# A change to a kernel

A Trainium2 kernel in Tile. Each change is traced through the code before it is run; then its result is given, and at the end why.

## The inputs

From the reference program:

~~~python
D_MODEL = 1024
BATCH = 1
SEQ = 512
DEPTH = 2
S5_WIDTH = D_MODEL // 2
S5_GROUP = 16
S5_GROUPS = S5_WIDTH // S5_GROUP
S5_STATE = 64
DT_MIN = 1e-3
DT_MAX = 1e-1
SB_WIDTH = D_MODEL - S5_WIDTH
SB_HEAD_DIM = 64
SB_HEADS = SB_WIDTH // SB_HEAD_DIM
SB_BLOCK = 128
EVEN_IN = S5_WIDTH + 3 * SB_WIDTH
CONV_WIDTH = D_MODEL
CONV_SIZE = 31
FFN_HIDDEN = 4 * D_MODEL
N_EVEN = (DEPTH + 1) // 2
N_ODD = DEPTH // 2
DEEPNORM_ALPHA = (2 * DEPTH) ** 0.25
DEEPNORM_BETA = (8 * DEPTH) ** -0.25
LN_EPS = 1e-5
kernel_name = "s5_stickbreak_conformer_deepnorm_hybrid"
~~~

## The kernel

This version passes the check below.

~~~python
import math
from contextlib import ExitStack
import concourse.bass as bass
import concourse.tile as tile
from concourse import mybir
from concourse.masks import make_identity
from concourse._compat import with_exitstack
F32 = mybir.dt.float32
F32R = mybir.dt.float32r
I32 = mybir.dt.int32
AF = mybir.ActivationFunctionType
ALU = mybir.AluOpType
PSUM = bass.MemoryType.PSUM
P = 128
T = 512
H = 256
D = 1024
KT = D // P
ALPHA = 4.0 ** 0.25
EPS = 1e-5
MAGIC = 12582912.0
LOG2E = 1.4426950408889634
LN2HI = 0.693359375
LN2LO = -2.12194440e-4
INV2PI = 0.15915494309189535
C1 = 6.28125
C2 = 0.0019350051879882812
C3 = 3.0199159819e-07
TWOPI = 6.2831850
GELU_C = 0.7978845608028654
GELU_A = 0.044715
CONV = 31
PE_TAPS = 8
FFN_BLOCKS = (8, 8, 8, 4, 4)
class Weights:
    def __init__(self, tc, ahead):
        self.tc, self.nc, self.ahead = tc, tc.nc, ahead
        self.slots, self.units, self.raw = [], [], None
        self.done, self.got, self.chunk, self.ready = 0, 0, {}, {}
    def add_slots(self, pool, n):
        self.slots += [(pool, len(self.slots) + i) for i in range(n)]
    def prep_to(self, n):
        with self.tc.high_priority():
            self._prep(n)
    def _prep(self, n):
        nc = self.nc
        while self.done < min(n, len(self.units)):
            key, src, nk, ncol, off, width = self.units[self.done]
            if key not in self.chunk:
                raw = self.raw.tile([P, nk, width], F32, tag="raw", name=f"raw{self.done}", bufs=2)
                nc.sync.dma_start(raw, src)
                self.chunk[key] = raw
            raw = self.chunk[key][:, :, off : off + ncol]
            pool, s = self.slots[self.done % len(self.slots)]
            hi = pool.tile([P, nk, ncol], F32R, tag=f"whi{s}", name=f"whi{self.done}", bufs=1)
            lo = pool.tile([P, nk, ncol], F32R, tag=f"wlo{s}", name=f"wlo{self.done}", bufs=1)
            nc.scalar.copy(hi, raw)
            nc.vector.tensor_sub(lo, raw, hi.bitcast(F32))
            self.ready[self.done] = (hi, lo)
            self.done += 1
    def next(self):
        self.prep_to(self.got + 1 + self.ahead)
        r = self.ready.pop(self.got)
        self.got += 1
        return r
def units_of(name, w, k0, nk, cols, width):
    ncol = 1024 // nk
    out = []
    for c in cols:
        base = c // width * width
        src = w[k0 * P : (k0 + nk) * P, base : base + width].rearrange("(k p) n -> p k n", p=P)
        out.append(((name, k0, base), src, nk, ncol, c - base, width))
    return out
SET = {AF.Sin: "trig_and_small", AF.Exp: "natural_log_exp_and_others", AF.Ln: "natural_log_exp_and_others",
       AF.Tanh: "sigmoid_and_others", AF.Sigmoid: "sigmoid_and_others", AF.Silu: "silu_and_others"}
NOSYNC = mybir.DependencyInfo(mybir.DependencyClass.NoSync, mybir.DependencyReason.DATA)
class Act:
    def __init__(self, tc):
        self.tc, self.nc, self.cur, self.load, self.run = tc, tc.nc, None, None, []
    def __call__(self, out, in_, func, **kw):
        want = SET.get(func)
        if want is None:
            return self.nc.scalar.activation(out, in_, func, **kw)
        if want != self.cur:
            load = self.nc.scalar.preload_act_table_set(want).ins
            for name in self.run:
                self.tc.add_manual_dep(load, name, NOSYNC, reason="table set")
            self.cur, self.load, self.run = want, load, []
        ins = self.nc.scalar.activation(out, in_, func, **kw).ins
        self.tc.add_manual_dep(ins, self.load.name, NOSYNC, reason="table set")
        self.run.append(ins.name)
@with_exitstack
def kernel_body(ctx: ExitStack, tc: tile.TileContext, a: dict, out: bass.AP):
    nc = tc.nc
    act = Act(tc)
    V, S, G, PE = nc.vector, nc.scalar, nc.gpsimd, nc.tensor
    cst = ctx.enter_context(tc.tile_pool(name="cst", bufs=1))
    pgp = ctx.enter_context(tc.tile_pool(name="pgp", bufs=1))
    def const(shape, name, dt=F32):
        return cst.tile(shape, dt, tag=name, name=name)
    def page(name, dt=F32R):
        return pgp.tile([P, T], dt, tag="pg", name=name, bufs=24)
    X = [const([P, T], f"X{j}") for j in range(KT)]
    ident = const([P, P], "ident")
    make_identity(nc, ident)
    cf = const([P, P], "cf")
    ones = const([P, P], "ones", F32R)
    negs = const([P, P], "negs", F32R)
    tri = const([P, P], "tri", F32R)
    V.memset(cf, 1.0 / D)
    V.tensor_copy(ones, cf)
    V.memset(cf, -1.0)
    V.tensor_copy(negs, cf)
    G.affine_select(cf, cf, pattern=[[-1, P]], compare_op=ALU.is_ge, fill=0.0, base=0, channel_multiplier=1)
    V.tensor_copy(tri, cf)
    cb = const([P, 2], "cb")
    V.memset(cb[:, 0:1], EPS)
    V.memset(cb[:, 1:2], math.pi / 2)
    eps_c, hpi_c = cb[:, 0:1], cb[:, 1:2]
    vecs = ["mix_b_in", "s5_b_glu", "mix_b_out", "ln1_g", "ln1_b", "ln2_g", "ln2_b", "ffn_b1", "ffn_b2",
            "conv_b_pw1", "conv_b_dw", "conv_ln_g", "conv_ln_b", "conv_b_pw2"]
    vrow, nrow = {}, 0
    for n in vecs:
        vrow[n] = nrow
        nrow += a[n].shape[0] * a[n].shape[1] // P
    PV = const([P, nrow], "PV")
    bq8 = const([P, 4], "bq8")
    wdw = const([P, KT, CONV], "wdw")
    def pv(n, i):
        return PV[:, vrow[n] + i : vrow[n] + i + 1]
    def split(hi, lo, src, eng=None):
        S.copy(hi, src)
        (eng or V).tensor_sub(lo, src, hi.bitcast(F32))
    def gemm(ps, w, ksl, xs, c0, c1, start=True, stop=True):
        hi, lo = w
        n = len(xs)
        for k in range(n):
            xh, xl = xs[k]
            for i, (u, v) in enumerate(((hi, xh), (hi, xl), (lo, xh))):
                PE.matmul(ps[:, c0:c1], u[:, k, ksl], v[:, c0:c1],
                          start=start and k == 0 and i == 0, stop=stop and k == n - 1 and i == 2)
    wpool = ctx.enter_context(tc.tile_pool(name="mw", bufs=1))
    mix = ExitStack()
    mps = mix.enter_context(tc.tile_pool(name="mps", bufs=2, space=PSUM))
    att = mix.enter_context(tc.tile_pool(name="att", bufs=2))
    s5 = mix.enter_context(tc.tile_pool(name="s5", bufs=1))
    w_in, w_glu, w_out = a["mix_w_in"][0], a["s5_w_glu"][0], a["mix_w_out"][0]
    units = units_of("u", w_in, 0, 8, range(0, 512, 128), 128)
    for p in range(4):
        for s in range(1, 4):
            units += units_of("qkv", w_in, 0, 8, [512 * s + 128 * p], 128)
    for j in range(2):
        units += units_of("glu", w_glu, 0, 4, [256 * j], 256)
        units += units_of("glu", w_glu, 0, 4, [512 + 256 * j], 256)
    units += units_of("mo", w_out, 0, 4, range(0, D, 256), 256)
    def psum(tag, name, bufs):
        return mps.tile([P, T], F32, tag=tag, name=name, bufs=bufs)
    def mm(name):
        return psum("mm", name, 2)
    def zz(name):
        return psum("z", name, 3)
    def s5ps(name):
        return psum("s5", name, 2)
    nat = s5.tile([96, P], F32, tag="nat", name="nat")
    V.memset(nat, 0.0)
    S.dma_start(nat[0:16, :], a["s5_lambda_re"][0].rearrange("(r g) n -> r (g n)", g=2))
    S.dma_start(nat[16:32, :], a["s5_lambda_im"][0].rearrange("(r g) n -> r (g n)", g=2))
    nsm = s5.tile([96, 34], F32, tag="nsm", name="nsm")
    S.dma_start(nsm[32:48, 0:2], a["s5_log_dt"][0].rearrange("(r g) -> r g", g=2))
    S.dma_start(nsm[64:80, 0:32], a["s5_d"][0].rearrange("(r f) -> r f", f=32))
    V.tensor_copy(nat[32:48].rearrange("r (g n) -> r g n", g=2), nsm[32:48, 0:2].unsqueeze(2).broadcast_to([16, 2, 64]))
    V.tensor_copy(nat[64:80].rearrange("r (t f) -> r t f", t=4), nsm[64:80, 0:32].unsqueeze(1).broadcast_to([16, 4, 32]))
    Braw = s5.tile([P, 2, 16, 16], F32, tag="Braw", name="Braw")
    Craw = [s5.tile([P, 4, P], F32, tag="sp", name=f"Craw{i}", bufs=6) for i in range(2)]
    for i, n in enumerate(("re", "im")):
        S.dma_start(Braw[:, i], a[f"s5_b_{n}"][0].rearrange("(r g) n q -> (g n) r q", g=2))
        csrc = a[f"s5_c_{n}"][0].rearrange("(i g) p n -> (g p) i n", i=4)
        for h in range(2):
            S.dma_start(Craw[i][:, :, h * 64 : (h + 1) * 64], csrc)
    xin = []
    with tc.high_priority():
        for j in range(KT):
            xt = att.tile([P, 4, P], F32, tag="spt" if j % 2 else "wt", name=f"xin{j}", bufs=3)
            nc.sync.dma_start(xt, a["x"][0][:, P * j : P * (j + 1)].rearrange("(b p) f -> p b f", p=P))
            xin.append(xt)
    W = Weights(tc, 2)
    W.add_slots(wpool, 3)
    W.raw, W.units = s5, units
    W.prep_to(2)
    rows = s5.tile([P, 2, P], F32, tag="sp", name="rows", bufs=6)
    V.memset(rows, 0.0)
    for n in vecs:
        src = a[n].rearrange("a (r f) -> (a r) f", f=P)
        r0, m = vrow[n], a[n].shape[0] * a[n].shape[1] // P
        done = 0
        while done < m:
            half, at = divmod(r0 + done, P)
            c = min(m - done, P - at)
            S.dma_start(rows[at : at + c, half, :], src[done : done + c])
            done += c
    parp = zz("parp")
    PE.transpose(parp[:, :96], nat, ident[:96, :96])
    par = s5.tile([P, 96], F32, tag="par", name="par")
    V.tensor_copy(par, parp[:, :96])
    xs = []
    for j in range(KT):
        ps = (mm if j % 2 else s5ps)(f"xT{j}")
        for b in range(4):
            PE.transpose(ps[:, b * P : (b + 1) * P], xin[j][:, b, :], ident)
        xh, xl = page(f"x0h{j}"), page(f"x0l{j}")
        split(xh, xl, ps)
        S.mul(X[j], ps, ALPHA)
        xs.append((xh, xl))
    LR, LI, LDT, DD = par[:, 0:16], par[:, 16:32], par[:, 32:48], par[:, 64:80]
    Cd = s5.tile([P, 2, 16, 16], F32, tag="Cd", name="Cd")
    for i in range(2):
        cp = zz(f"cp{i}")
        for b in range(4):
            PE.transpose(cp[:, b * P : (b + 1) * P], Craw[i][:, b, :], ident)
        cv = cp.rearrange("p (r g q) -> p r g q", g=2, q=16)
        for h in range(2):
            hp = slice(h * 64, h * 64 + 64)
            V.tensor_copy(Cd[hp, i], cv[hp, :, h, :])
    cnt = [0]
    def small(w=16, dt=F32):
        cnt[0] += 1
        return s5.tile([P, w], dt, tag=f"sm{cnt[0]}", name=f"sm{cnt[0]}")
    def ts(o, x, s1, s2, op0, op1):
        V.tensor_scalar(o, x, s1, s2, op0=op0, op1=op1)
        return o
    def tt(o, x, y, op):
        V.tensor_tensor(o, x, y, op=op)
        return o
    def stt(o, x, s, y, op0, op1):
        V.scalar_tensor_tensor(o, x, s, y, op0=op0, op1=op1)
        return o
    def exps(x):
        xc = ts(small(), x, -87.0, 88.0, ALU.max, ALU.min)
        k = ts(small(), xc, LOG2E, MAGIC, ALU.mult, ALU.add)
        ts(k, k, MAGIC, None, ALU.subtract, ALU.bypass)
        r = stt(small(), k, -LN2HI, xc, ALU.mult, ALU.add)
        stt(r, k, -LN2LO, r, ALU.mult, ALU.add)
        s = ts(small(), r, 1.0 / math.factorial(8), None, ALU.mult, ALU.bypass)
        for n in range(7, 0, -1):
            stt(s, s, 1.0 / math.factorial(n), r, ALU.add, ALU.mult)
        ki = ts(small(16, I32), k, 127.0, 8388608.0, ALU.add, ALU.mult)
        p2 = ki.bitcast(F32)
        e = stt(small(), s, 1.0, p2, ALU.add, ALU.mult)
        m = tt(small(), s, p2, ALU.mult)
        em1 = stt(small(), p2, -1.0, m, ALU.add, ALU.add)
        return e, em1
    ts(LR, LR, -1e-4, None, ALU.min, ALU.bypass)
    dt, _ = exps(LDT)
    er, em1 = exps(tt(small(), LR, dt, ALU.mult))
    th = tt(small(), LI, dt, ALU.mult)
    kk = ts(small(), th, INV2PI, MAGIC, ALU.mult, ALU.add)
    ts(kk, kk, MAGIC, None, ALU.subtract, ALU.bypass)
    for c in (C1, C2, C3):
        stt(th, kk, -c, th, ALU.mult, ALU.add)
    sn, cs, ab = small(), small(), small()
    act(sn, th, AF.Sin, scale=0.5)
    act(ab, th, AF.Abs)
    act(cs, ab, AF.Sin, bias=hpi_c, scale=-0.5)
    t1 = tt(small(), er, sn, ALU.mult)
    mi = stt(small(), t1, 2.0, cs, ALU.mult, ALU.mult)
    tt(t1, t1, sn, ALU.mult)
    mr = stt(small(), t1, -2.0, em1, ALU.mult, ALU.add)
    d2, t2 = small(), small()
    tt(d2, LR, LR, ALU.mult)
    tt(t2, LI, LI, ALU.mult)
    tt(d2, d2, t2, ALU.add)
    V.reciprocal(d2, d2)
    cr, ci = small(), small()
    tt(cr, mr, LR, ALU.mult)
    tt(t2, mi, LI, ALU.mult)
    tt(cr, cr, t2, ALU.add)
    tt(cr, cr, d2, ALU.mult)
    tt(ci, mi, LR, ALU.mult)
    tt(t2, mr, LI, ALU.mult)
    tt(ci, ci, t2, ALU.subtract)
    tt(ci, ci, d2, ALU.mult)
    PW = s5.tile([P, 2, 5, 16], F32, tag="PW", name="PW")
    V.memset(PW[:, 0, 0, :], 1.0)
    V.memset(PW[:, 1, 0, :], 0.0)
    ts(PW[:, 0, 1, :], mr, 1.0, None, ALU.add, ALU.bypass)
    V.tensor_copy(PW[:, 1, 1, :], mi)
    def cmul(oR, oI, xR, xI, yR, yI, shape):
        m = [s5.tile(shape, F32, tag=f"cm{len(shape)}{i}", name="cm") for i in range(2)]
        tt(m[0], xR, yR, ALU.mult)
        tt(m[1], xI, yI, ALU.mult)
        oR(m[0], m[1])
        tt(m[0], xR, yI, ALU.mult)
        tt(m[1], xI, yR, ALU.mult)
        oI(m[0], m[1])
    def sub_to(o):
        return lambda x, y: tt(o, x, y, ALU.subtract)
    def add_to(o):
        return lambda x, y: tt(o, x, y, ALU.add)
    for k in (2, 3, 4):
        h = 1 if k < 4 else 2
        cmul(sub_to(PW[:, 0, k, :]), add_to(PW[:, 1, k, :]), PW[:, 0, k - h, :], PW[:, 1, k - h, :],
             PW[:, 0, h, :], PW[:, 1, h, :], [P, 16])
    EE = s5.tile([P, 2, 4, 16], F32, tag="EE", name="EE")
    crb, cib = cr.unsqueeze(1).broadcast_to([P, 4, 16]), ci.unsqueeze(1).broadcast_to([P, 4, 16])
    def rev(o, op):
        def f(x, y):
            for k in range(4):
                tt(o[:, 3 - k, :], x[:, k, :], y[:, k, :], op)
        return f
    cmul(rev(EE[:, 0], ALU.subtract), rev(EE[:, 1], ALU.add), PW[:, 0, 0:4, :], PW[:, 1, 0:4, :], crb, cib, [P, 4, 16])
    r4, u4, uh, ul = small(), small(), small(), small()
    tt(r4, er, er, ALU.mult)
    tt(r4, r4, r4, ALU.mult)
    ts(u4, th, 4.0 * INV2PI, None, ALU.mult, ALU.bypass)
    ts(kk, u4, MAGIC, MAGIC, ALU.add, ALU.subtract)
    tt(u4, u4, kk, ALU.subtract)
    ts(uh, u4, 4096.0, MAGIC, ALU.mult, ALU.add)
    ts(uh, uh, MAGIC, 1.0 / 4096.0, ALU.subtract, ALU.mult)
    tt(ul, u4, uh, ALU.subtract)
    cii = s5.tile([P, P], I32, tag="cii", name="cii")
    G.iota(cii, pattern=[[1, P]], base=0, channel_multiplier=0)
    cix = s5.tile([P, P], F32, tag="cix", name="cix")
    V.tensor_copy(cix, cii)
    def q4(x, q):
        return x[:, 4 * q : 4 * q + 4]
    def spage(name, tag="sp", bufs=6):
        return s5.tile([P, 4, P], F32, tag=tag, name=name, bufs=bufs)
    tabs = []
    for q in range(4):
        fa, fb, fr = spage(f"fa{q}"), spage(f"fb{q}"), spage(f"fr{q}")
        cb4 = cix.unsqueeze(1).broadcast_to([P, 4, P])
        V.tensor_tensor(fa, cb4, q4(uh, q).unsqueeze(2).broadcast_to([P, 4, P]), op=ALU.mult)
        V.tensor_tensor(fb, cb4, q4(ul, q).unsqueeze(2).broadcast_to([P, 4, P]), op=ALU.mult)
        ts(fr, fa, MAGIC, MAGIC, ALU.add, ALU.subtract)
        V.tensor_tensor(fa, fa, fr, op=ALU.subtract)
        V.tensor_tensor(fa, fa, fb, op=ALU.add)
        ts(fr, fa, MAGIC, MAGIC, ALU.add, ALU.subtract)
        V.tensor_tensor(fa, fa, fr, op=ALU.subtract)
        tc_, ts_ = spage(f"tc{q}", "tabc", 4), spage(f"ts{q}", "tabs", 4)
        act(ts_, fa, AF.Sin, scale=TWOPI)
        act(fb, fa, AF.Abs)
        act(tc_, fb, AF.Sin, bias=hpi_c, scale=-TWOPI)
        tabs.append((tc_, ts_))
    Gx = s5.tile([P, 2, 4, 4, 2, 16], F32, tag="Gx", name="Gx")
    Cx = s5.tile([P, 2, 4, 5, 2, 16], F32, tag="Cx", name="Cx")
    Tx = s5.tile([P, 4, P], F32, tag="Tx", name="Tx")
    Sx = s5.tile([P, 2, 4, P], F32, tag="Sx", name="Sx")
    for t_ in (Gx, Cx, Tx, Sx):
        V.memset(t_, 0.0)
    U = s5.tile([P, 16, P], F32, tag="U", name="U")
    vv = []
    def halves(o, op, neg=False):
        def f(x, y):
            for h in range(2):
                hp = slice(h * 64, h * 64 + 64)
                dst = o[hp, :, :, h, :]
                if neg:
                    stt(dst, x[hp], -1.0, y[hp], ALU.mult, op)
                else:
                    tt(dst, x[hp], y[hp], op)
        return f
    def s5_quarter(q):
        bR, bI = (q4(Braw[:, i], q).unsqueeze(2).broadcast_to([P, 4, 4, 16]) for i in range(2))
        eR, eI = (EE[:, i, :, 4 * q : 4 * q + 4].rearrange("p t r -> p r t").unsqueeze(3).broadcast_to([P, 4, 4, 16])
                  for i in range(2))
        cmul(halves(Gx[:, 0], ALU.subtract), halves(Gx[:, 1], ALU.add), eR, eI, bR, bI, [P, 4, 4, 16])
        cR, cI = (q4(Cd[:, i], q).unsqueeze(2).broadcast_to([P, 4, 5, 16]) for i in range(2))
        pR, pI = (PW[:, i, :, 4 * q : 4 * q + 4].rearrange("p t r -> p r t").unsqueeze(3).broadcast_to([P, 4, 5, 16])
                  for i in range(2))
        cmul(halves(Cx[:, 0], ALU.subtract), halves(Cx[:, 1], ALU.subtract, True), pR, pI, cR, cI, [P, 4, 5, 16])
        gt = []
        for i in range(2):
            gp = s5ps(f"gp{q}{i}")
            for r in range(4):
                PE.transpose(gp[:, r * P : (r + 1) * P], Gx[:, i, r].rearrange("p t g q -> p (t g q)"), ident)
            g_ = spage(f"gt{q}{i}", f"gt{i}", 1)
            S.copy(g_, gp.rearrange("p (r c) -> p r c", r=4))
            gt.append(g_)
        tp = s5ps(f"tp{q}")
        for r in range(4):
            for t in range(4):
                for i in range(2):
                    PE.matmul(tp[32 * t : 32 * t + 32, r * P + 32 * t : (r + 1) * P],
                              Gx[:, i, r, 3].rearrange("p g q -> p (g q)"),
                              Cx[:, i, r, 0 : 4 - t].rearrange("p t g q -> p (t g q)"),
                              start=i == 0, stop=i == 1, tile_position=(0, 32 * t))
        tpv = tp.rearrange("p (r c) -> p r c", r=4)
        for t in range(4):
            pp = slice(32 * t, 32 * t + 32)
            V.tensor_copy(Tx[pp, :, 32 * t :], tpv[pp, :, 32 * t :])
        co, si = tabs[q]
        vR, vI = s5ps(f"vR{q}"), s5ps(f"vI{q}")
        for r in range(4):
            PE.matmul(vR[:, r * P : (r + 1) * P], gt[0][:, r], U[:, 4 * q + r], start=True, stop=True)
        for r in range(4):
            PE.matmul(vI[:, r * P : (r + 1) * P], gt[1][:, r], U[:, 4 * q + r], start=True, stop=True)
        vRv, vIv = (x.rearrange("p (r c) -> p r c", r=4) for x in (vR, vI))
        m1, m2, m3, m4 = (spage(f"m{k}{q}") for k in range(4))
        tt(m1, vRv, co, ALU.mult)
        tt(m4, vRv, si, ALU.mult)
        tt(m2, vIv, si, ALU.mult)
        tt(m3, vIv, co, ALU.mult)
        G.tensor_tensor(m1, m1, m2, op=ALU.add)
        G.tensor_tensor(m3, m3, m4, op=ALU.subtract)
        for r in range(4):
            rb = r4[:, 4 * q + r : 4 * q + r + 1].broadcast_to([P, P])
            V.tensor_tensor_scan(m2[:, r], rb, m1[:, r], 0.0, op0=ALU.mult, op1=ALU.add)
            V.tensor_tensor_scan(m4[:, r], rb, m3[:, r], 0.0, op0=ALU.mult, op1=ALU.add)
        n1, n2 = spage(f"n1{q}"), spage(f"n2{q}")
        tt(m1, m2, co, ALU.mult)
        G.tensor_tensor(n1, m4, si, op=ALU.mult)
        tt(m3, m4, co, ALU.mult)
        G.tensor_tensor(n2, m2, si, op=ALU.mult)
        tt(Sx[:, 0, :, 1:], m1[:, :, : P - 1], n1[:, :, : P - 1], ALU.subtract)
        tt(Sx[:, 1, :, 1:], m3[:, :, : P - 1], n2[:, :, : P - 1], ALU.add)
        yp = s5ps(f"yp{q}")
        for r in range(4):
            o = yp[:, r * P : (r + 1) * P]
            PE.matmul(o, Tx[:, r], U[:, 4 * q + r], start=True, stop=False)
            for i in range(2):
                PE.matmul(o, Cx[:, i, r, 1:5].rearrange("p t g q -> p (t g q)"), Sx[:, i, r], start=False, stop=i == 1)
        for r in range(4):
            stt(U[:, 4 * q + r], U[:, 4 * q + r], DD[:, 4 * q + r : 4 * q + r + 1], yp[:, r * P : (r + 1) * P], ALU.mult, ALU.add)
        vv.append(U[:, 4 * q : 4 * q + 4])
    def in_proj(tile_i, name):
        w = W.next()
        ps = mm(name)
        gemm(ps, w, slice(0, P), xs, 0, T)
        return ps, pv("mix_b_in", tile_i)
    u0 = mm("u0")
    gemm(u0, W.next(), slice(0, P), xs, 0, T)
    pvp = zz("pvp")
    for i in range(2):
        PE.transpose(pvp[:, i * P : (i + 1) * P], rows[:, i, :], ident)
    V.tensor_copy(PV, pvp[:, :nrow])
    V.tensor_scalar(bq8, PV[:, vrow["mix_b_in"] + 4 : vrow["mix_b_in"] + 8], 0.125, None, op0=ALU.mult)
    Ud = [tc.dram_tile([P, T], F32, name=f"Ud{j}") for j in range(4)]
    for j in range(4):
        ps, b = in_proj(j, f"u{j}") if j else (u0, pv("mix_b_in", 0))
        up = att.tile([P, T], F32, tag="wt", name=f"ue{j}", bufs=3)
        act(up.rearrange("p (t c) -> p c t", t=4), ps.rearrange("p (c t) -> p c t", t=4), AF.Identity, bias=b)
        nc.sync.dma_start(Ud[j], up)
        for t in range(4):
            nc.sync.dma_start(U[32 * t : 32 * t + 32, 4 * j : 4 * j + 4, :],
                              Ud[j].rearrange("(r f) (t c) -> t f r c", r=4, t=4)[t])
    def qkv(p):
        r = []
        for s, n in enumerate("qkv"):
            ps, b = in_proj(4 + 4 * s + p, f"{n}{p}")
            t_ = att.tile([P, T], F32, tag=n, name=f"{n}{p}")
            if s == 0:
                act(t_, ps, AF.Identity, bias=bq8[:, p : p + 1], scale=0.125)
            else:
                act(t_, ps, AF.Identity, bias=b)
            r.append(t_)
        return r
    cat = [None] * KT
    def attention(p, q_, k_, v_):
        vps = zz(f"vt{p}")
        for b in range(4):
            PE.transpose(vps[:, b * P : (b + 1) * P], v_[:, b * P : (b + 1) * P], ident)
        vt = att.tile([P, 4, P], F32, tag="vt", name=f"vt{p}")
        V.tensor_copy(vt, vps.rearrange("p (b c) -> p b c", b=4))
        av = psum("av", f"av{p}", 1)
        for h in range(2):
            R = slice(64 * h, 64 * h + 64)
            sps = {}
            for kb in range(3, -1, -1):
                N, c0, nm = T - P * kb, P * kb, f"{p}{h}{kb}"
                z = zz(f"z{nm}")
                PE.matmul(z[:, :N], k_[R, c0 : c0 + P], q_[R, c0:], start=True, stop=True)
                sp = att.tile([P, T], F32, tag="spt", name=f"sp{nm}", bufs=3)[:, :N]
                act(sp, z[:, :N], AF.Abs)
                act(sp, sp, AF.Exp, scale=-1.0)
                act(sp, sp, AF.Ln, bias=1.0)
                stt(sp, z[:, :N], 0.0, sp, ALU.max, ALU.add)
                G.affine_select(sp[:, :P], sp[:, :P], pattern=[[1, P]], compare_op=ALU.is_gt, fill=0.0,
                                base=0, channel_multiplier=-1)
                hi = att.tile([P, N], F32R, tag=f"sh{kb}", name=f"sh{nm}", bufs=1)
                lo = att.tile([P, N], F32R, tag=f"sl{kb}", name=f"sl{nm}", bufs=1)
                V.tensor_copy(hi, sp)
                V.tensor_sub(lo, sp, hi.bitcast(F32))
                sps[kb] = (hi, lo)
                for k2 in range(3, kb - 1, -1):
                    for i in range(2):
                        PE.matmul(z[:, P * (k2 - kb) : N], tri if k2 == kb else negs, sps[k2][i],
                                  start=False, stop=k2 == kb and i == 1, skip_group_check=True)
                w_ = att.tile([P, T], F32, tag="wt", name=f"w{nm}", bufs=3)[:, :N]
                act(w_, z[:, :N], AF.Exp)
                G.affine_select(w_[:, :P], w_[:, :P], pattern=[[1, P]], compare_op=ALU.is_gt, fill=0.0,
                                base=0, channel_multiplier=-1)
                PE.matmul(av[R, c0:], vt[:, kb, R], w_, start=kb == 3, stop=kb == 0, skip_group_check=True)
        ch, cl = page(f"ch{p}"), page(f"cl{p}")
        split(ch, cl, av)
        cat[4 + p] = (ch, cl)
    ys = []
    def gelu():
        Yd = [tc.dram_tile([P, T], F32, name=f"Yd{j}") for j in range(4)]
        for q in range(4):
            g1 = spage(f"g1{q}")
            act(g1, vv[q], AF.Square)
            ts(g1, g1, GELU_A, 1.0, ALU.mult, ALU.add)
            tt(g1, g1, vv[q], ALU.mult)
            act(g1, g1, AF.Tanh, scale=GELU_C)
            stt(g1, g1, 1.0, vv[q], ALU.add, ALU.mult)
            for t in range(4):
                nc.sync.dma_start(Yd[q].rearrange("(r f) (t c) -> t f r c", r=4, t=4)[t], g1[32 * t : 32 * t + 32])
            yf = att.tile([P, T], F32, tag="wt", name=f"yf{q}", bufs=3)
            nc.sync.dma_start(yf, Yd[q])
            yh, yl = page(f"yh{q}"), page(f"yl{q}")
            act(yh, yf, AF.Copy, scale=0.5)
            stt(yl, yf, 0.5, yh.bitcast(F32), ALU.mult, ALU.subtract)
            ys.append((yh, yl))
    def glu():
        for j in range(2):
            wv, wg = W.next(), W.next()
            for i in range(2):
                m, sl = 2 * j + i, slice(i * P, (i + 1) * P)
                pg_, pv_ = mm(f"gg{m}"), mm(f"gv{m}")
                gemm(pg_, wg, sl, ys, 0, T)
                gemm(pv_, wv, sl, ys, 0, T)
                sg = spage(f"sg{m}").rearrange("p r c -> p (r c)")
                act(sg, pg_, AF.Sigmoid, bias=pv("s5_b_glu", 4 + m))
                o = spage(f"go{m}").rearrange("p r c -> p (r c)")
                stt(sg, pv_, pv("s5_b_glu", m), sg, ALU.add, ALU.mult)
                V.tensor_copy(o.rearrange("p (c t) -> p t c", t=4), sg.rearrange("p (t c) -> p t c", t=4))
                ch, cl = page(f"gh{m}"), page(f"gl{m}")
                split(ch, cl, o)
                cat[m] = (ch, cl)
    h0 = qkv(0)
    s5_quarter(0)
    s5_quarter(1)
    h1 = qkv(1)
    attention(0, *h0)
    s5_quarter(2)
    s5_quarter(3)
    h2 = qkv(2)
    gelu()
    attention(1, *h1)
    h3 = qkv(3)
    attention(2, *h2)
    glu()
    attention(3, *h3)
    def accum(W, nps, xk, name, ncol):
        for j in range(KT):
            if j % (ncol // P) == 0:
                w = W.next()
            ps = nps(f"ac{name}{j}")
            gemm(ps, w, slice((j % (ncol // P)) * P, (j % (ncol // P) + 1) * P), xk, 0, T)
            tt(X[j], X[j], ps, ALU.add)
    accum(W, mm, cat[0:4], "mo", 256)
    mix.close()
    wp2 = ctx.enter_context(tc.tile_pool(name="w2", bufs=1))
    hid = ctx.enter_context(tc.tile_pool(name="hid", bufs=1))
    nps_ = ctx.enter_context(tc.tile_pool(name="nps", bufs=6, space=PSUM))
    sps_ = ctx.enter_context(tc.tile_pool(name="stp", bufs=2, space=PSUM))
    def nps(name):
        return nps_.tile([P, T], F32, tag="n", name=name)
    def stp(name):
        return sps_.tile([P, T], F32, tag="st", name=name)
    PADW = 544
    def hpage(name, dt=F32R, w=T):
        return hid.tile([P, PADW], dt, tag="hid", name=name, bufs=24)[:, :w]
    def tmp2(name, dt=F32):
        return hid.tile([P, T], dt, tag="tmp", name=name, bufs=8)
    units = units_of("mo", w_out, 4, 4, range(0, D, 256), 512)
    for layer in range(2):
        if layer:
            for j in range(0, 1024, 256):
                for i in range(2):
                    units += units_of("pw1", a["conv_w_pw1"][0], 0, 8, [j + 128 * i], 256)
                    units += units_of("pw1", a["conv_w_pw1"][0], 0, 8, [1024 + j + 128 * i], 256)
            units += units_of("pw2", a["conv_w_pw2"][0], 0, 4, range(0, D, 256), 512)
            units += units_of("pw2", a["conv_w_pw2"][0], 4, 4, range(0, D, 256), 512)
        k0 = 0
        for nb in FFN_BLOCKS:
            units += units_of(f"f1{layer}", a["ffn_w1"][layer], 0, 8, range(k0 * P, (k0 + nb) * P, 128), 256)
            units += units_of(f"f2{layer}", a["ffn_w2"][layer], k0, nb, range(0, D, 1024 // nb), 256 if nb == 8 else 512)
            k0 += nb
    W.add_slots(wp2, 3)
    W.raw = wp2
    W.units += units
    def ffn(layer, xs, last):
        k0 = 0
        res = None
        for bi, nb in enumerate(FFN_BLOCKS):
            hs = []
            lead = 4 if bi == 0 else 0
            held = []
            for i in range(lead):
                held.append((W.next(), nps(f"f{layer}{k0 + i}")))
            for c0, c1 in HALVES:
                for w, ps in held:
                    gemm(ps, w, slice(0, P), xs, c0, c1)
            for i in range(nb):
                m = k0 + i
                if i < lead:
                    ps = held[i][1]
                else:
                    w, ps = W.next(), nps(f"f{layer}{m}")
                    gemm(ps, w, slice(0, P), xs, 0, T)
                r = tmp2(f"fr{layer}{m}")
                act(r, ps, AF.Relu, bias=pv("ffn_b1", 32 * layer + m))
                tt(r, r, r, ALU.mult)
                hh, hl = hpage(f"hh{layer}{m}"), hpage(f"hl{layer}{m}")
                split(hh, hl, r)
                hs.append((hh, hl))
            if bi < len(FFN_BLOCKS) - 1:
                accum(W, nps, hs, f"f{layer}{bi}", 1024 // nb)
            else:
                ln = LN(f"f{layer}", tmp2, stp)
                for c0, c1 in tail(W, nps, hs, ln, lambda j: ("ffn_b2", 8 * layer + j)):
                    if res is None and not last:
                        res = new_x(f"xf{layer}")
                    ln_to_x(ln, c0, c1, lambda j: ("ln2_g", 8 * layer + j), lambda j: ("ln2_b", 8 * layer + j), res,
                            keep=not last)
                    if last:
                        write_out(c0, c1)
            k0 += nb
        return res
    def write_out(c0, c1):
        for b in range(c0 // P, c1 // P):
            for f in range(2):
                ps = nps(f"o{b}{f}")
                for i in range(4):
                    PE.transpose(ps[:, i * P : (i + 1) * P], X[4 * f + i][:, b * P : (b + 1) * P], ident)
                o = tmp2(f"ot{b}{f}")
                S.copy(o, ps)
                nc.sync.dma_start(out[0][b * P : (b + 1) * P, 512 * f : 512 * (f + 1)], o)
    class LN:
        def __init__(self, name, tmp, st):
            self.n, self.tmp, self.st, self.s, self.prev = name, tmp, st, {}, {}
        def add(self, j, y, c0, c1):
            if j == 0:
                self.prev[c0] = y
                return
            if j == 1:
                self.s[c0] = self.tmp(f"s{self.n}{c0}")
                G.tensor_tensor(self.s[c0][:, c0:c1], self.prev[c0][:, c0:c1], y[:, c0:c1], op=ALU.add)
            else:
                G.tensor_tensor(self.s[c0][:, c0:c1], self.s[c0][:, c0:c1], y[:, c0:c1], op=ALU.add)
        def colmean(self, src, c0, c1, nm):
            hi, lo = self.tmp(f"{nm}h{self.n}{c0}", F32R), self.tmp(f"{nm}l{self.n}{c0}", F32R)
            split(hi[:, c0:c1], lo[:, c0:c1], src[:, c0:c1])
            ps = self.st(f"{nm}p{self.n}{c0}")
            PE.matmul(ps[:, c0:c1], ones, hi[:, c0:c1], start=True, stop=False)
            PE.matmul(ps[:, c0:c1], ones, lo[:, c0:c1], start=False, stop=True)
            return ps[:, c0:c1]
        def norm(self, ys, c0, c1):
            mu = self.colmean(self.s[c0], c0, c1, "m")
            q = None
            for j, y in enumerate(ys):
                y = y[:, c0:c1]
                tt(y, y, mu, ALU.subtract)
                sq = self.tmp(f"sq{self.n}{c0}{j}")
                act(sq[:, c0:c1], y, AF.Square)
                if q is None:
                    q = sq
                else:
                    G.tensor_tensor(q[:, c0:c1], q[:, c0:c1], sq[:, c0:c1], op=ALU.add)
            var = self.colmean(q, c0, c1, "v")
            r, t_ = self.tmp(f"r{self.n}{c0}")[:, c0:c1], self.tmp(f"t{self.n}{c0}")[:, c0:c1]
            act(r, var, AF.Ln, bias=eps_c)
            act(r, r, AF.Exp, scale=-0.5)
            stt(t_, var, EPS, r, ALU.add, ALU.mult)
            tt(t_, t_, r, ALU.mult)
            ts(t_, t_, -0.5, 1.5, ALU.mult, ALU.add)
            tt(r, r, t_, ALU.mult)
            return r
    def ln_to_x(ln, c0, c1, g, b, xs, keep=True):
        r = ln.norm(X, c0, c1)
        for j in range(KT):
            y = X[j][:, c0:c1]
            tt(y, y, r, ALU.mult)
            ts(y, y, pv(*g(j)), pv(*b(j)), ALU.mult, ALU.add)
            if keep:
                split(xs[j][0][:, c0:c1], xs[j][1][:, c0:c1], y)
                S.mul(y, y, ALPHA)
    HALVES = ((0, H), (H, T))
    def tail(W, nps, xk, ln, bias):
        ws = [W.next() for _ in range(4)]
        for c0, c1 in HALVES:
            for j in range(KT):
                ps = nps(f"tl{ln.n}{c0}{j}")
                gemm(ps, ws[j // 2], slice((j % 2) * P, (j % 2 + 1) * P), xk, c0, c1)
                stt(X[j][:, c0:c1], ps[:, c0:c1], pv(*bias(j)), X[j][:, c0:c1], ALU.add, ALU.add)
                ln.add(j, X[j], c0, c1)
            yield c0, c1
    def new_x(name):
        return [(page(f"{name}h{j}"), page(f"{name}l{j}")) for j in range(KT)]
    ln = LN("a", tmp2, stp)
    xs = None
    gen = tail(W, nps, cat[4:8], ln, lambda j: ("mix_b_out", j))
    for c0, c1 in gen:
        if xs is None:
            xs = new_x("x1")
        ln_to_x(ln, c0, c1, lambda j: ("ln1_g", j), lambda j: ("ln1_b", j), xs)
    xs = ffn(0, xs, False)
    wn = hid.tile([CONV, D], F32, tag="wn", name="wn")
    nc.sync.dma_start(wn, a["conv_w_dw"][0])
    for f in range(2):
        ps = stp(f"wd{f}")
        for i in range(4):
            PE.transpose(ps[:, i * 32 : i * 32 + CONV], wn[:, (4 * f + i) * P : (4 * f + i + 1) * P], ident[:CONV, :CONV])
        V.tensor_copy(wdw[:, 4 * f : 4 * f + 4, :], ps[:, :P].rearrange("p (i t) -> p i t", t=32)[:, :, :CONV])
    wdh = const([P, KT, PE_TAPS], "wdh", F32R)
    wdl = const([P, KT, PE_TAPS], "wdl")
    V.tensor_copy(wdh, wdw[:, :, :PE_TAPS])
    V.tensor_sub(wdl, wdw[:, :, :PE_TAPS], wdh.bitcast(F32))
    lnc = LN("c", tmp2, stp)
    acc = []
    held = []
    for i in range(4):
        held.append((W.next(), nps(f"pw{i}")))
    for c0, c1 in HALVES:
        for w, ps in held:
            gemm(ps, w, slice(0, P), xs, c0, c1)
    PAD = CONV - 1
    for j in range(KT):
        if j < 2:
            vps, gps = held[2 * j][1], held[2 * j + 1][1]
        else:
            vps, gps = nps(f"pv{j}"), nps(f"pg{j}")
            gemm(vps, W.next(), slice(0, P), xs, 0, T)
            gemm(gps, W.next(), slice(0, P), xs, 0, T)
        sg = tmp2(f"csg{j}")
        act(sg, gps, AF.Sigmoid, bias=pv("conv_b_pw1", 8 + j))
        hp = hpage(f"hp{j}", F32, PAD + T)
        V.memset(hp[:, :PAD], 0.0)
        stt(hp[:, PAD:], vps, pv("conv_b_pw1", j), sg, ALU.add, ALU.mult)
        hh, hl = hpage(f"hph{j}", F32R, PAD + T), hpage(f"hpl{j}", F32R, PAD + T)
        split(hh, hl, hp)
        cps = nps(f"cv{j}")
        for t in range(PE_TAPS):
            dh = hid.tile([P, P], F32R, tag="dh", name=f"dh{j}{t}", bufs=3)
            dl = hid.tile([P, P], F32R, tag="dl", name=f"dl{j}{t}", bufs=3)
            G.tensor_tensor(dh, ident, wdh.bitcast(F32)[:, j, t : t + 1].broadcast_to([P, P]), op=ALU.mult)
            G.tensor_tensor(dl, ident, wdl[:, j, t : t + 1].broadcast_to([P, P]), op=ALU.mult)
            for i, (u, v) in enumerate(((dh, hh), (dh, hl), (dl, hh))):
                PE.matmul(cps, u, v[:, t : t + T], start=t == 0 and i == 0, stop=t == PE_TAPS - 1 and i == 2)
        y = hpage(f"cy{j}", F32)
        ts(y, hp[:, PE_TAPS : PE_TAPS + T], wdw[:, j, PE_TAPS : PE_TAPS + 1], pv("conv_b_dw", j), ALU.mult, ALU.add)
        for t in range(PE_TAPS + 1, CONV):
            stt(y, hp[:, t : t + T], wdw[:, j, t : t + 1], y, ALU.mult, ALU.add)
        tt(y, y, cps, ALU.add)
        acc.append(y)
        for c0, c1 in HALVES:
            lnc.add(j, y, c0, c1)
    cs_ = new_x("cs")
    for c0, c1 in HALVES:
        r = lnc.norm(acc, c0, c1)
        for j in range(KT):
            y = acc[j][:, c0:c1]
            tt(y, y, r, ALU.mult)
            act(y, y, AF.Silu, bias=pv("conv_ln_b", j), scale=pv("conv_ln_g", j))
            split(cs_[j][0][:, c0:c1], cs_[j][1][:, c0:c1], y)
    accum(W, nps, cs_[0:4], "pw2", 256)
    ln = LN("p", tmp2, stp)
    xs = None
    for c0, c1 in tail(W, nps, cs_[4:8], ln, lambda j: ("conv_b_pw2", j)):
        if xs is None:
            xs = new_x("x3")
        ln_to_x(ln, c0, c1, lambda j: ("ln1_g", 8 + j), lambda j: ("ln1_b", 8 + j), xs)
    ffn(1, xs, True)
_INS = ["x", "ln1_g", "ln1_b", "ln2_g", "ln2_b", "ffn_w1", "ffn_b1", "ffn_w2", "ffn_b2", "mix_w_in", "mix_b_in",
        "s5_lambda_re", "s5_lambda_im", "s5_log_dt", "s5_b_re", "s5_b_im", "s5_c_re", "s5_c_im", "s5_d", "s5_w_glu",
        "s5_b_glu", "mix_w_out", "mix_b_out", "conv_w_pw1", "conv_b_pw1", "conv_w_dw", "conv_b_dw", "conv_ln_g",
        "conv_ln_b", "conv_w_pw2", "conv_b_pw2"]
def kernel(**inputs):
    import numpy as _np
    import concourse.bacc as _bacc
    import concourse.tile as _tile
    from concourse import mybir as _mybir
    from concourse.bass_utils import run_bass_kernel_spmd as _run
    nc = _bacc.Bacc("TRN2", target_bir_lowering=False, num_devices=1)
    arrays, args = {}, {}
    for name in _INS:
        v = _np.ascontiguousarray(inputs[name])
        arrays[f"in_{name}_dram"] = v
        args[name] = nc.dram_tensor(f"in_{name}_dram", v.shape, _mybir.dt.from_np(v.dtype), kind="ExternalInput").ap()
    o = nc.dram_tensor("out_0_dram", (1, 512, 1024), _mybir.dt.float32, kind="ExternalOutput").ap()
    with _tile.TileContext(nc) as tc:
        kernel_body(tc, args, o)
    r = _run(nc, [arrays], core_ids=[0])
    return r.results[0]["out_0_dram"]
~~~

## The check

Each version is built for the chip and then run in the instruction-level simulator with its race detector on. The run must end, and the outputs must be finite and agree with the reference within bounds. A version can fail by a data race, a semaphore race, a deadlock, NaN or inf, wrong values, a read of memory that it has not written, or a refusal by the build. The simulator fills memory that was never written with NaN and refuses most reads of bytes that still belong to an earlier tile. Tile gives a tile its slot at its first write; tiles of one tag take their slots in the order in which the code first writes them, while other ready work may be reordered; a deadlock over slots is found when the kernel is built.

## Change 1, to the kernel above

~~~diff
--- before.py
+++ after.py
@@ -170,13 +170,6 @@
     S.dma_start(nsm[64:80, 0:32], a["s5_d"][0].rearrange("(r f) -> r f", f=32))
     V.tensor_copy(nat[32:48].rearrange("r (g n) -> r g n", g=2), nsm[32:48, 0:2].unsqueeze(2).broadcast_to([16, 2, 64]))
     V.tensor_copy(nat[64:80].rearrange("r (t f) -> r t f", t=4), nsm[64:80, 0:32].unsqueeze(1).broadcast_to([16, 4, 32]))
-    Braw = s5.tile([P, 2, 16, 16], F32, tag="Braw", name="Braw")
-    Craw = [s5.tile([P, 4, P], F32, tag="sp", name=f"Craw{i}", bufs=6) for i in range(2)]
-    for i, n in enumerate(("re", "im")):
-        S.dma_start(Braw[:, i], a[f"s5_b_{n}"][0].rearrange("(r g) n q -> (g n) r q", g=2))
-        csrc = a[f"s5_c_{n}"][0].rearrange("(i g) p n -> (g p) i n", i=4)
-        for h in range(2):
-            S.dma_start(Craw[i][:, :, h * 64 : (h + 1) * 64], csrc)
     xin = []
     with tc.high_priority():
         for j in range(KT):
@@ -187,6 +180,13 @@
     W.add_slots(wpool, 3)
     W.raw, W.units = s5, units
     W.prep_to(2)
+    Braw = s5.tile([P, 2, 16, 16], F32, tag="Braw", name="Braw")
+    Craw = [s5.tile([P, 4, P], F32, tag="sp", name=f"Craw{i}", bufs=6) for i in range(2)]
+    for i, n in enumerate(("re", "im")):
+        nc.sync.dma_start(Braw[:, i], a[f"s5_b_{n}"][0].rearrange("(r g) n q -> (g n) r q", g=2))
+        csrc = a[f"s5_c_{n}"][0].rearrange("(i g) p n -> (g p) i n", i=4)
+        for h in range(2):
+            nc.sync.dma_start(Craw[i][:, :, h * 64 : (h + 1) * 64], csrc)
     rows = s5.tile([P, 2, P], F32, tag="sp", name="rows", bufs=6)
     V.memset(rows, 0.0)
     for n in vecs:
@@ -196,7 +196,7 @@
         while done < m:
             half, at = divmod(r0 + done, P)
             c = min(m - done, P - at)
-            S.dma_start(rows[at : at + c, half, :], src[done : done + c])
+            nc.sync.dma_start(rows[at : at + c, half, :], src[done : done + c])
             done += c
     parp = zz("parp")
     PE.transpose(parp[:, :96], nat, ident[:96, :96])
@@ -206,11 +206,24 @@
     for j in range(KT):
         ps = (mm if j % 2 else s5ps)(f"xT{j}")
         for b in range(4):
-            PE.transpose(ps[:, b * P : (b + 1) * P], xin[j][:, b, :], ident)
+            last = PE.transpose(ps[:, b * P : (b + 1) * P], xin[j][:, b, :], ident).ins
         xh, xl = page(f"x0h{j}"), page(f"x0l{j}")
         split(xh, xl, ps)
         S.mul(X[j], ps, ALPHA)
         xs.append((xh, xl))
+    Cd = s5.tile([P, 2, 16, 16], F32, tag="Cd", name="Cd")
+    with tc.issue_after(last):
+        for i in range(2):
+            cp = zz(f"cp{i}")
+            for b in range(4):
+                PE.transpose(cp[:, b * P : (b + 1) * P], Craw[i][:, b, :], ident)
+            cv = cp.rearrange("p (r g q) -> p r g q", g=2, q=16)
+            for h in range(2):
+                hp = slice(h * 64, h * 64 + 64)
+                V.tensor_copy(Cd[hp, i], cv[hp, :, h, :])
+        pvp = zz("pvp")
+        for i in range(2):
+            PE.transpose(pvp[:, i * P : (i + 1) * P], rows[:, i, :], ident)
     LR, LI, LDT, DD = par[:, 0:16], par[:, 16:32], par[:, 32:48], par[:, 64:80]
     Cd = s5.tile([P, 2, 16, 16], F32, tag="Cd", name="Cd")
     for i in range(2):
@@ -429,9 +442,6 @@
         return ps, pv("mix_b_in", tile_i)
     u0 = mm("u0")
     gemm(u0, W.next(), slice(0, P), xs, 0, T)
-    pvp = zz("pvp")
-    for i in range(2):
-        PE.transpose(pvp[:, i * P : (i + 1) * P], rows[:, i, :], ident)
     V.tensor_copy(PV, pvp[:, :nrow])
     V.tensor_scalar(bq8, PV[:, vrow["mix_b_in"] + 4 : vrow["mix_b_in"] + 8], 0.125, None, op0=ALU.mult)
     Ud = [tc.dram_tile([P, T], F32, name=f"Ud{j}") for j in range(4)]
~~~

### Trace

1. The diff, hunk by hunk.
- Hunk 1 removes the `Braw` and `Craw` allocations and their six ScalarE-queue DMAs from ahead of the `xin` loads.
- Hunk 2 puts them back after `W.prep_to(2)`, now issued by `nc.sync`. Tags `Braw` and `sp` (6 slots); shapes and slices are unchanged.
- Hunk 3 moves the `rows` loads from the ScalarE queue to `nc.sync`. Tag `sp`.
- Hunk 4 keeps `last`, the final x transpose. It adds a new `Cd` tile (tag `Cd`, pool `s5`, `bufs=1`) and an `issue_after(last)` block with `cp0`, `cp1`, four copies into `Cd`, and `pvp` (PSUM tag `z`, 3 slots). The old `Cd = s5.tile(...)` and its loop remain as context lines after the block.
- Hunk 5 removes the `pvp` allocation and transposes from after the `u0` gemm. `V.tensor_copy(PV, pvp[:, :nrow])` stays there.

2. Are the moved DMAs legal and complete? All are fp32 to fp32 copies from DRAM to SBUF, with no cast and no accumulate. The Trainium skill, "DMA: Bandwidth & Descriptors", sends plain copies to SP or ACT, so the sync queue is legal. `Craw[i]` gets columns 0:64 and 64:128 for h = 0, 1, so all 4×128 columns are written. `Braw[:, 0]` and `Braw[:, 1]` cover the tile. Tag `sp` is still first written in the order Craw0, Craw1, `rows`, taking three of six slots at once.

3. Can the sync queue block on itself? It now carries xin0..7, raw0, raw1, Braw, Craw and rows. Tag `wt` has 3 slots for xin0, 2, 4, 6, so xin6 waits for the transposes of xin0, and xin7 likewise waits for xin1. Those transposes read only `xin` and `ident`. The transposes that read `Craw` and `rows` are put behind `last` by `tc.issue_after(last)`, so TensorE does not wait on these loads ahead of the x transposes. No cycle forms here.

4. Is `rows` ordered and fully written? `V.memset(rows, 0.0)` covers all 2×128 columns, and the DMAs overwrite parts of it under Tile's write-after-write tracking. `nrow` = 16+8+8+16·4+64+16+16+8·4+8 = 232, which is below the 256 columns of `pvp` written by the two transposes. `pvp[:, :232]` is all written data.

5. Two tiles are named `Cd`. Call the new one CdA and the kept one CdB. Both use tag `Cd` with one slot. CdA is written by four copies (i = 0, 1; h = 0, 1), and the name is then rebound, so no line reads CdA. Its release depends only on those four writes, which read the new `cp0` and `cp1`. CdB takes the slot afterwards and is filled by the kept loop. `s5_quarter` reads `Cd[:, i]`, which is CdB with the same values as before. Does a repeated name get refused? The passing kernel creates several tiles with `name="cm"` in one tag inside `cmul`, and the builder built them, so a repeated name within a tag has been accepted. SBUF does not grow, since the tag is shared.

6. Tag `z`, three slots, in write order:
- parp takes slot 0 and is freed by `V.tensor_copy(par, parp[:, :96])`.
- New cp0 takes slot 1 and new cp1 takes slot 2. Each is freed by two VectorE copies into CdA.
- pvp takes the slot parp freed and holds it until the PV copy.
- Old cp0 and old cp1 come next, then `vt0` and the attention `z` tiles.

The question is whether holding pvp starves the old cp tiles. While pvp holds one slot, the two others come free after the CdA copies, which need Craw, the empty `Cd` slot and, through `issue_after`, `last`. Old cp0 takes one and old cp1 the other. Their readers write CdB, whose slot is freed by the same CdA copies. Even under strict rotation, old cp0 follows new cp0 and old cp1 follows new cp1. The next tile, `vt0`, follows pvp, and the PV copy comes before it in the code.

7. What frees pvp? `V.tensor_copy(PV, pvp[:, :nrow])` reads only pvp and writes the constant tile PV. It waits on nothing later in the code. Ahead of it in the code stand the S5 setup and the table loop, which do not read PV.

8. Tag `sp` through the table loop. Before the change, `rows` was held until the transposes after `u0`; now it is freed earlier. Craw0 and Craw1 each have eight transpose readers instead of four.
- q = 0: fa0, fb0 and fr0 take the three free slots.
- q = 1: fa1, fb1 and fr1 need Craw0, Craw1 and rows, or slots freed by q = 0.
- q = 3: these tiles reuse slots of earlier trips.

Craw is freed by the old cp transposes, which need `z` slots, and step 6 shows these come free without the tables. The q = 0 tiles are freed by `ts`, `tensor_tensor` and the Sin and Abs activations, whose only bias tile is `cb` and not PV. Every wait for an `sp` slot here points to an earlier line, so tag `sp` closes no cycle by itself.

9. The `issue_after` edges. `last` is the transpose of j = 7, b = 3, into `mm("xT7")`. Edges go from the ten TensorE transposes in the block (4+4+2) to `last`, which is earlier in program order. `last` needs xin7, `ident`, and the `mm` slot freed by the split and `S.mul` of xT3. None of these depends on the block. The old cp transposes lack the edge, but as `z` tiles they are first written after pvp, and so they also follow `last`. `.ins` is taken from an instruction result as in `Act`, and `tc.issue_after(ins)` is the documented form. Its handling of a transpose is not printed.

10. PSUM banks. The pool holds mm 2, z 3, s5 2 and av 1, which is 8 banks as before. The Trainium skill, "PSUM — Partial Sum Buffer", warns that two engines on one bank and quadrant collide. Each cp tile and pvp has its own bank, written by TensorE and read by VectorE through tracked tile accesses. The transposes span full rows, so no two row tiles share a bank. The cp transposes write columns 0:512, and `cv[hp, :, h, :]` reads inside them. Each copy has one PSUM input and an fp32 SBUF output.

11. The removed block. Its two transposes sat on TensorE after the `u0` gemm and carried only tracked waits on `rows`, `ident` and a `z` slot. The same waits go with them to the new place. PV is still written before `bq8` and before the `ue0` bias read. The `rows` transposes now stand ahead of `u0` in the code, which changes timing only.

12. Weighing. No certain fault was found. The duplicated `Cd` loop is redundant work whose result is replaced by identical values. The riskiest new access is pvp holding a `z` slot across both old cp tiles, together with CdB waiting on the unread CdA. It is closed by `V.tensor_copy(Cd[hp, i], cv[hp, :, h, :])` in the new block, which frees two `z` slots and the `Cd` slot with no later dependency. What remains possible is a builder objection to the repeated names or to the unread tile, and after that a scheduling cycle. The forecast is that this version passes.

Verdict before the run: it passes the check (chance of passing: 77 in 100).

### Result

The version passed the check.

## Why change 1 passed

A near version deadlocked:

~~~text
DeadlockException: Deadlock detected!
Tile xin6_123 (needed by I-124, InstDMACopy from kernel.py::177) is waiting for a slot of tag 'wt' of pool 'att' (bufs=3); all of that tag's slots are held by xin0_111, xin2_115, xin4_119.
Tile xin7_125 (needed by I-126, InstDMACopy from kernel.py::177) is waiting for a slot of tag 'spt' of pool 'att' (bufs=3); all of that tag's slots are held by xin1_113, xin3_117, xin5_121.
Tile whi3_615 (needed by I-617, InstTensorCopy from kernel.py::57) is waiting for a slot of tag 'whi0' of pool 'mw' (bufs=1); all of that tag's slots are held by whi0_129.
[cut]
~~~

From that version to this one:

~~~diff
--- before.py
+++ after.py
@@ -212,18 +212,17 @@
         S.mul(X[j], ps, ALPHA)
         xs.append((xh, xl))
+    Cd = s5.tile([P, 2, 16, 16], F32, tag="Cd", name="Cd")
     with tc.issue_after(last):
+        for i in range(2):
+            cp = zz(f"cp{i}")
+            for b in range(4):
+                PE.transpose(cp[:, b * P : (b + 1) * P], Craw[i][:, b, :], ident)
+            cv = cp.rearrange("p (r g q) -> p r g q", g=2, q=16)
+            for h in range(2):
+                hp = slice(h * 64, h * 64 + 64)
+                V.tensor_copy(Cd[hp, i], cv[hp, :, h, :])
         pvp = zz("pvp")
         for i in range(2):
             PE.transpose(pvp[:, i * P : (i + 1) * P], rows[:, i, :], ident)
-    LR, LI, LDT, DD = par[:, 0:16], par[:, 16:32], par[:, 32:48], par[:, 64:80]
-    xs = []
-    for j in range(KT):
-        ps = (mm if j % 2 else s5ps)(f"xT{j}")
-        for b in range(4):
-            last = PE.transpose(ps[:, b * P : (b + 1) * P], xin[j][:, b, :], ident).ins
-        xh, xl = page(f"x0h{j}"), page(f"x0l{j}")
-        split(xh, xl, ps)
-        S.mul(X[j], ps, ALPHA)
-        xs.append((xh, xl))
     LR, LI, LDT, DD = par[:, 0:16], par[:, 16:32], par[:, 32:48], par[:, 64:80]
     Cd = s5.tile([P, 2, 16, 16], F32, tag="Cd", name="Cd")
~~~

The tight place is the `xin` loads. Eight tiles share six slots: tag `wt` holds xin0, 2, 4, 6 and tag `spt` holds xin1, 3, 5, 7, each with `bufs=3`. xin6 can load only when an earlier `wt` tile is released. Here each tile is read in one loop, by `PE.transpose(ps[:, b * P : (b + 1) * P], xin[j][:, b, :], ident)`, so xin0 is free after trip j = 0.

The near version held that loop twice. xin0, 2 and 4 then stayed live until the second copy read them. Tile first writes the tiles of one tag in code order, so the second `xT0` (tag `s5`) follows the first `xT6`, which reads xin6. The message shows xin6_123 waiting on `wt`, held by xin0_111, xin2_115 and xin4_119; xin7_125 waits likewise on `spt`, likely through tag `mm`. The PSUM side of the cycle is inferred, as the message is cut. whi3_615 is likely a consequence: whi0_129 is read by the `u0` gemm, which needs `xs`.

This version repeats the `Cd` loop instead, which is harmless. Both `Craw` tiles fit in `sp` at once, and the first `Cd` is freed by its own four `V.tensor_copy(Cd[hp, i], cv[hp, :, h, :])` writes. No run on the chip is shown.

The trace in hindsight. The forecast was right. Steps 3, 5 and 6 decided it: xin0 is released by its own transposes, the first `Cd` by its four writes, and two `z` slots come free while `pvp` holds one. Step 12 ranked `pvp` riskiest; the near run broke on the `xin` slots of step 3.

Step 4 is false in "`nrow` = … = 232": it counts one 8 too many, and 16+8+8+64+64+16+16+32 = 224, still below 256. The vector shapes are not printed; the sum of 224 rests on the `pv` indices, which give no further 8.

Step 3 says too much in "The transposes that read `Craw` and `rows` are put behind `last` by `tc.issue_after(last)`": the eight `Craw` transposes of the kept loop are outside that block, and it is step 9 that puts them after `last`, through the write order of tag `z`.

Step 5 leaned on the passing code for repeated names, and step 9 on unprinted `issue_after` handling. The result settles both, and the unread tile, for this build.

To carry over. When an edit leaves a block twice or adds a later reader, count the tiles of each tag it reads against `bufs`. If a tag has more tiles than slots, check that an earlier tile's last reader does not have to follow, by tag write order, an instruction that needs the waiting tile.
